# A change to a kernel

A Trainium2 kernel in Tile. Each change is traced through the code before it is run; then its result is given, and at the end why.

## The inputs

From the reference program:

~~~python
D_MODEL = 1024
BATCH = 1
SEQ = 256
DEPTH = 1
HEAD_DIM = 64
FOX_HEADS = 8
NSA_HEADS = 8
NSA_KV_GROUPS = 2
NSA_HPG = NSA_HEADS // NSA_KV_GROUPS
FOX_WIDTH = FOX_HEADS * HEAD_DIM
NSA_WIDTH = NSA_HEADS * HEAD_DIM
NSA_KV_WIDTH = NSA_KV_GROUPS * HEAD_DIM
CMP_BLOCK = 32
CMP_STRIDE = 16
SEL_BLOCK = 64
SEL_TOPN = 16
WINDOW = 512
FOX_Q_BLOCK = 128
NSA_Q_BLOCK = 64
REL_BUCKETS = 32
REL_MAX_DIST = 128
N_EXPERTS = 32
TOP_K = 4
D_EXPERT = D_MODEL
SWIGLU_LIMIT = 7.0
SWIGLU_ALPHA = 1.702
MOE_BLOCK = 256
RMS_EPS = 1e-6
NEG = -1e30
BIG = 1e9
IN_SIZES = (FOX_WIDTH, FOX_WIDTH, FOX_WIDTH, FOX_HEADS, NSA_WIDTH,
            NSA_KV_WIDTH, NSA_KV_WIDTH, NSA_KV_WIDTH, NSA_KV_WIDTH, NSA_KV_WIDTH, NSA_KV_WIDTH,
            3 * NSA_HEADS, D_MODEL, D_MODEL)
IN_WIDTH = sum(IN_SIZES)
kernel_name = "hybrid_fox_nsa_moe_block"
_drawn_inputs = setup_inputs
def setup_inputs(seed: int = 0) -> dict:
    key = jax.random.key(seed)
    ks = jax.random.split(key, 32)
    f32 = jnp.float32
    L, D, E, F = DEPTH, D_MODEL, N_EXPERTS, D_EXPERT
    def nrm(k, shape, s):
        return jax.random.normal(k, shape, f32) * s
    return {
        "x": nrm(ks[0], (BATCH, SEQ, D), 1.0),
        "c": nrm(ks[1], (BATCH, D), 1.0),
        "w_ada": nrm(ks[2], (L, D, 6 * D), 0.5 * D ** -0.5),
        "b_ada": nrm(ks[3], (L, 6 * D), 0.02),
        "g_mix_pre": 1.0 + nrm(ks[4], (L, D), 0.05),
        "g_mix_post": 1.0 + nrm(ks[5], (L, D), 0.05),
        "w_in": nrm(ks[6], (L, D, IN_WIDTH), D ** -0.5),
        "b_forget": jax.random.uniform(ks[7], (L, FOX_HEADS), f32, 3.0, 6.0),
        "pe_k": nrm(ks[8], (L, CMP_BLOCK, HEAD_DIM), 0.5),
        "pe_v": nrm(ks[9], (L, CMP_BLOCK, HEAD_DIM), 0.5),
        "w_cmp_k": nrm(ks[10], (L, CMP_BLOCK * HEAD_DIM, HEAD_DIM), (CMP_BLOCK * HEAD_DIM) ** -0.5),
        "w_cmp_v": nrm(ks[11], (L, CMP_BLOCK * HEAD_DIM, HEAD_DIM), (CMP_BLOCK * HEAD_DIM) ** -0.5),
        "w_fox_proj": nrm(ks[12], (L, FOX_WIDTH, D), FOX_WIDTH ** -0.5),
        "w_nsa_proj": nrm(ks[13], (L, NSA_WIDTH, D), NSA_WIDTH ** -0.5),
        "w_mix_out": nrm(ks[14], (L, D, D), D ** -0.5),
        "rel_bias": nrm(ks[15], (REL_BUCKETS, NSA_HEADS), 0.5),
        "g_ffn_pre": 1.0 + nrm(ks[16], (L, D), 0.05),
        "g_ffn_post": 1.0 + nrm(ks[17], (L, D), 0.05),
        "w_router": nrm(ks[18], (L, D, E), D ** -0.5),
        "b_router": nrm(ks[19], (L, E), 0.01),
        "w_gate": nrm(ks[20], (L, E, D, F), D ** -0.5),
        "b_gate": nrm(ks[21], (L, E, F), 0.01),
        "w_up": nrm(ks[22], (L, E, D, F), D ** -0.5),
        "b_up": nrm(ks[23], (L, E, F), 0.01),
        "w_down": nrm(ks[24], (L, E, F, D), F ** -0.5),
        "b_down": nrm(ks[25], (L, E, D), 0.01),
    }
def setup_inputs(seed=0):
    import zlib
    import numpy as np
    out = dict(_drawn_inputs(seed))
    spreads = {}
    factors = {'pe_k': 8.0,
     'g_ffn_post': 4.176,
     'b_router': 3.065,
     'b_gate': 8.0,
     'b_up': 8.0,
     'b_down': 8.0}
    for name, (base, spread) in spreads.items():
        noise = np.random.default_rng([zlib.crc32(name.encode()), seed]).standard_normal(out[name].shape)
        drawn = base * np.exp(spread * noise) if base else spread * noise
        out[name] = __import__('jax').numpy.asarray(drawn.astype(out[name].dtype))
    for name, factor in factors.items():
        out[name] = (out[name] * factor).astype(out[name].dtype)
    return out
~~~

## The kernel

This version passes the check below. Parts that the changes do not touch are left out, as marked.

~~~python
import math
from contextlib import ExitStack
import numpy as np
import concourse.bass as bass
import concourse.tile as tile
from concourse import mybir
from concourse._compat import with_exitstack
F32 = mybir.dt.float32
F32R = mybir.dt.float32r
BF = mybir.dt.bfloat16
I32 = mybir.dt.int32
U32 = mybir.dt.uint32
AF = mybir.ActivationFunctionType
OP = mybir.AluOpType
AX = mybir.AxisListType
ET = mybir.EngineType
S, D = 256, 1024
KT = D // 128
NE, TOPK = 32, 4
# ... lines 20 to 23 left out
SL = 32
C_ID, C_IOTA, C_SLOT, C_ES, C_NP = 0, 128, 256, 259, 291
# ... lines 26 to 28 left out
def shape_constants():
    c = np.zeros((128, C_NP), np.float32)
    f = np.zeros((128, C_NF), np.float32)
    p = np.arange(128)
    c[:, C_ID:C_ID + 128] = np.eye(128)
    f[:, C_U:C_U + 128] = p[:, None] <= p[None, :]
    f[:, C_CM + 128:C_CM + 256] = np.where(p[None, :] <= p[:, None], 0.0, NEG)
    c[:, C_IOTA:C_IOTA + 128] = p[None, :] + 1
    f[:, C_BD:C_BD + 8] = (p[:, None] // 16) == np.arange(8)[None, :]
# ... lines 38 to 44 stand in the diff
    f[:, C_FL:C_FL + 128] = np.eye(128)[::-1]
    b = np.zeros((32, 768), np.float32)
    dist = 255 - np.arange(384)
    n = np.maximum(dist, 0)
    large = 16 + (np.log(np.maximum(n, 1).astype(np.float32) / np.float32(16.0))
                  / np.float32(math.log(MAXDIST / 16)) * np.float32(16.0)).astype(np.int32)
    bucket = np.where(n < 16, n, np.minimum(large, NBUCKET - 1))
    ok = dist >= 0
    b[bucket[ok], np.arange(384)[ok]] = 1.0
    b[:8, 384:] = np.where(ok, 0.0, NEG)[None, :]
    return np.concatenate([c, f], 1), b
@with_exitstack
def block_kernel(ctx: ExitStack, tc: tile.TileContext, consts_d, buck_d, params_d, relb_d, x_d, xT_d, wada_d, win1_d, win2_d, win3_d,
                 wc_d, wfox_d, wnsa_d, wmix_d, wr_d, bias_d, wg_d, wu_d, wd_d, out_d):
    nc = tc.nc
    PS = bass.MemoryType.PSUM
    pers = ctx.enter_context(tc.tile_pool(name="pers", bufs=1, side="left"))
    pz = ctx.enter_context(tc.tile_pool(name="two", bufs=1, side="left"))
    A_BUFS, B_BUFS, C_BUFS, SPLITS = 7, 5, 3, 3
    poolA = ctx.enter_context(tc.tile_pool(name="strA", bufs=A_BUFS, side="left"))
    ring = [(poolA, "wa")] * A_BUFS
    ring_pos = [0]
    def stream(src, cut=False):
        pool, tag = ring[ring_pos[0] % len(ring)]
        ring_pos[0] += 1
        t = pool.tile([128, 2048], F32, name=tag, tag=tag, **({"bufs": SPLITS} if tag == "sp" else {}))
        n, cols = src.shape[1], src.shape[2]
# ... lines 72 to 81 left out
    fa = frA.enter_context(tc.tile_pool(name="frA", bufs=1, side="right"))
# ... lines 83 to 85 left out
    fb = frB.enter_context(tc.tile_pool(name="frB", bufs=1, side="right"))
# ... lines 87 to 96 left out
    def load_ada(v, qs=range(4)):
        for q in qs:
            ada_w[v, q] = stream(tile_of(wada_d[4 * v + q], 2))
    ada_w = {}
    buck = fb.tile([32, 768], F32, name="buck", tag="L3p", bufs=2)
# ... lines 102 to 105 left out
    for q in range(4):
        load_ada(1, (q,))
        load_ada(0, (q,))
        w = stream(tile_of(win1_d[q], 2))
        first_w.append((w[:, :, :288], w[:, :, 288:], stream(tile_of(win2_d[q], 2))))
    cstF = fa.tile([128, C_NF], F32, name="cstF")
    ucum = cstF[:, C_U:C_U + 128]
    def ps_pj(name="pj"):
        return pp.tile([128, 512], F32, name=name, tag="pj", bufs=2)
    def ps_s(name="sS"):
        return pp.tile([128, 2, 512], F32, name=name, tag="sS", bufs=2)
    def ps_t(name="pT"):
        return pp.tile([128, 512], F32, name=name, tag="pT", bufs=1)
    def ps_o(name="pO"):
        return pp.tile([128, 512], F32, name=name, tag="pO", bufs=1)
    small = pers
    def rsqrt(v, name):
        w = pers.tile([128, 4], F32, name=name)
        wi = w.bitcast(I32)
        nc.vector.tensor_scalar(w[:, 0:1], v[:, 0:1], 1.0 / D, EPS, op0=OP.mult, op1=OP.add)
        nc.vector.scalar_tensor_tensor(w[:, 0:1], v[:, 1:2], 1.0 / D, w[:, 0:1], op0=OP.mult, op1=OP.add)
# ... lines 127 to 130 left out
        for _ in range(3):
            nc.vector.tensor_scalar(t, w[:, 0:1], y, y, op0=OP.mult, op1=OP.mult)
            nc.vector.tensor_scalar(y, t, 1.5, y, op0=OP.add, op1=OP.mult)
        return y
    def square_sum(src, scr, ss):
# ... lines 136 to 142 stand in the diff
    for b in range(2):
        ps = ps_pj("cbp")
        for j in range(4):
            nc.tensor.transpose(ps[:, j * 128:(j + 1) * 128], scol[:, 4 * b + j:4 * b + j + 1].to_broadcast([128, 128]), ident)
        (nc.vector.tensor_copy if b else nc.scalar.copy)(cb_[:, b * 512:(b + 1) * 512], ps)
    xn = fc.tile([128, 4, D], F32, name="xn", tag="mg")
    xn = [xn[:, i, :] for i in range(2)]
    ss = pers.tile([128, 2, 2], F32, name="xss")
# ... lines 151 to 158 left out
    rrev = fb.tile([8, 384], F32, name="rrev", tag="p0", bufs=2)
# ... lines 160 to 162 left out
    adaT = pers.tile([128, 48], F32, name="adaT")
    def ada(v, qs=range(4)):
        for q in qs:
            for r in range(2):
                n = 8 * v + 2 * q + r
                w = ada_w[v, q][:, r, :]
                nc.vector.tensor_tensor_reduce(out=w, in0=w, in1=cb_, scale=1.0,
# ... lines 170 to 176 stand in the diff
        blk_w[BLK[i]] = [stream(tile_of(win3_d[2 * i + h], 4)) for h in range(2)]
    nc.sync.dma_start(cstF, consts_d[:, C_NP:])
    btr = stream(bass.AP(tensor=scr.tensor, offset=scr.offset, ap=[[1, 128], [384, 8], [1, 256]]))
    wc = stream(wc_d.rearrange("p (r d) -> p r d", r=32))
    wck, wcv = wc[:, 0:16, :], wc[:, 16:32, :]
    bb = pers.tile([96, 3, D], BF, name="bb")
    es3 = pers.tile([96, 32], BF, name="es3")
    nc.gpsimd.tensor_copy(es3, cst[:96, C_ES:C_ES + 32])
    bsrc = [stream(tile_of(bias_d[:, 0:2 * D], 2)), stream(tile_of(bias_d[:, 2 * D:], 1))]
    for m in range(3):
        bs = bsrc[m // 2][:96, m % 2, :]
        nc.gpsimd.tensor_copy(bb[:, m, :], bs)
        for g in (1, 2, 2):
            r = slice(32 * g, 32 * g + 32)
            nc.gpsimd.tensor_tensor(bs[r, :], bs[r, :], bb[r, m, :], op=OP.subtract)
            nc.gpsimd.tensor_copy(bb[r, m, :], bs[r, :])
    wr = fa.tile([128, KT, 32], F32, name="wr")
    nc.sync.dma_start(wr, wr_d.rearrange("p (k e) -> p k e", k=KT))
    hhi = pz.tile([128, KT, S], F32R, name="hhi", tag="hzh")
    hlo = pz.tile([128, KT, S], F32R, name="hlo", tag="hzl")
    def split(w, n, cols):
        t = pz.tile([128, 2, 1024], F32R, name="wsp", tag="sp", bufs=SPLITS)
# ... lines 199 to 201 left out
        nc.scalar.copy(hv, w)
        nc.vector.tensor_tensor(lv, w, hv.bitcast(F32), op=OP.subtract)
        return hv, lv
    def mm_T(ps, q, hv, lv):
        for k2 in range(2):
            kt = 2 * q + k2
            for ct in range(4):
                o = ps[ct // 2][:, (ct % 2) * 256:(ct % 2 + 1) * 256]
                c = slice(ct * 128, (ct + 1) * 128)
                nc.tensor.matmul(o, hv[:, k2, c], hhi[:, kt, :], start=(kt == 0 and ct % 2 == 0), stop=False,
                                 skip_group_check=True)
                nc.tensor.matmul(o, hv[:, k2, c], hlo[:, kt, :], start=False, stop=False, skip_group_check=True)
                nc.tensor.matmul(o, lv[:, k2, c], hhi[:, kt, :], start=False, stop=(kt == KT - 1),
                                 skip_group_check=True)
# ... lines 216 to 227 left out
        ps = [ps_pj("pjT") for _ in range(2)]
# ... lines 229 to 233 left out
        ps = [ps_pj("pjN") for _ in range(2)]
# ... lines 235 to 348 left out
        def f(b, ps):
            nc.scalar.mul(dst[:, 2 * b:2 * b + 2, :], ps, 0.125)
        return f
    def ev_copy(dst):
        def f(b, ps):
            nc.vector.tensor_copy(dst[:, 2 * b:2 * b + 2, :], ps)
# ... lines 355 to 376 left out
    nc.vector.tensor_reduce(mc, lc, axis=AX.X, op=OP.max)
    nc.vector.tensor_tensor(lc, lc, mc[:, :, None].to_broadcast([128, 16, 16]), op=OP.subtract)
    nc.scalar.activation(lc, lc, AF.Exp)
    nc.vector.tensor_reduce(mc, lc, axis=AX.X, op=OP.add)
# ... lines 381 to 422 left out
    def attend(L, v, ops, first, last):
# ... lines 424 to 427 left out
        p0 = fb.tile([128, 2, 256], F32, name="p0", tag="p0", bufs=2)
# ... lines 429 to 434 left out
        for g in range(2):
            nc.tensor.matmul(ops[64 * g:64 * g + 64, 0:256], v(g, 0), p0[:, g, :], start=first, stop=False,
                             skip_group_check=True)
        for g in range(2):
            nc.tensor.matmul(ops[64 * g:64 * g + 64, 128:256], v(g, 1), p1[:, g, :], start=False, stop=last,
                             skip_group_check=True)
# ... lines 441 to 443 left out
    def nsa_pair(j):
        ops = ps_o("nO")
        nc.tensor.matmul(ops[:, :S], vbd[:, 2 * j:2 * j + 2, :].rearrange("p g d -> p (g d)"), pcT, start=True, stop=False,
                         skip_group_check=True)
# ... lines 448 to 454 left out
    def fox_pair(j):
        def decay(sps):
            for g in range(2):
                h = 2 * j + g
                for i, o, n in ((1, 0, 256), (0, 256, 128)):
                    nc.tensor.matmul(sps[:, g, o:o + n], hsn[:, h:h + 1].to_broadcast([128, 128]), XC[:, 0:n],
                                     start=False, stop=False, skip_group_check=True)
                    nc.tensor.matmul(sps[:, g, o:o + n], XC[:, i * 128:(i + 1) * 128],
                                     hs[:, h:h + 1].to_broadcast([128, n]), start=False, stop=True,
                                     skip_group_check=True)
# ... lines 465 to 471 left out
    def ev_mg(c):
        def f(b, ps):
            (nc.scalar.copy if b else nc.vector.tensor_copy)(mg[:, 4 * c + 2 * b:4 * c + 2 * b + 2, :], ps)
# ... lines 475 to 478 left out
    load_ada(2)
    load_blk(4)
    load_ada(4)
    load_blk(5)
    load_ada(3)
    load_blk(6)
    xT = stream(tile_of(xT_d, KT))
# ... lines 486 to 489 left out
    def ev_fv(i, ps):
        (nc.scalar.copy if i else nc.vector.tensor_copy)(vf[:, i, :], ps)
    proj_N(blk_w["fv"], ev_fv)
    nsa_pair(3)
    for c in range(4):
        fox_pair(c)
        proj_T(blk_w[("mf0", "mf1", "mn0", "mn1")[c]], ev_mg(c))
        if c < 3:
            ada((2, 4, 3)[c])
    frB.close()
    poolB = ctx.enter_context(tc.tile_pool(name="strB", bufs=B_BUFS, side="left", reuse_waits="tile"))
# ... lines 501 to 503 left out
        return tile_of(w[k0 // 2], 2)
    w_fox = [stream(rows_src(wfox_d, 2 * a, 2)) for a in range(2)]
    w_nsa = [stream(rows_src(wnsa_d, 2 * a, 2)) for a in range(2)]
    w_mix = [stream(rows_src(wmix_d, 2 * a, 2)) for a in range(4)]
    nc.scalar.activation(mg[:, 0:8, :], mg[:, 0:8, :], AF.Sigmoid)
# ... lines 509 to 515 stand in the diff
    nc.vector.tensor_tensor(a2, a2, par[:, P_GFPRE:P_GFPRE + 8], op=OP.mult)
    G1 = fa.tile([128, D], F32, name="G1")
    for b in range(2):
        pt = ps_t("gT")
        for k in range(4):
            nc.tensor.transpose(pt[:, k * 128:(k + 1) * 128],
                                gp1[:, 4 * b + k:4 * b + k + 1].to_broadcast([128, 128]), ident)
        nc.scalar.copy(G1[:, b * 512:(b + 1) * 512], pt)
    zt = {}
    for half in range(2):
        for br, ws in (("f", w_fox), ("n", w_nsa)):
            ps = ps_s("oP")
            for a in range(2):
                hv, lv = split(ws[a][:, :, half * 512:(half + 1) * 512], 2, 512)
                for k2 in range(2):
                    j = 2 * a + k2
                    for ct in range(4):
                        o = ps[:, ct // 2, (ct % 2) * 256:(ct % 2 + 1) * 256]
                        c = slice(ct * 128, (ct + 1) * 128)
                        nc.tensor.matmul(o, hv[:, k2, c], y_hi[br][:, j, :], start=(j == 0 and ct % 2 == 0), stop=False,
                                         skip_group_check=True)
                        nc.tensor.matmul(o, hv[:, k2, c], y_lo[br][:, j, :], start=False, stop=False,
                                         skip_group_check=True)
                        nc.tensor.matmul(o, lv[:, k2, c], y_hi[br][:, j, :], start=False, stop=(j == 3),
                                         skip_group_check=True)
            for b in range(2):
# ... lines 542 to 545 left out
                else:
                    nc.vector.tensor_tensor(mg[:, 8 + n0:10 + n0, :], src, mg[:, 8 + n0:10 + n0, :], op=OP.mult)
                    nc.vector.tensor_tensor(mg[:, n0:n0 + 2, :], mg[:, n0:n0 + 2, :], mg[:, 8 + n0:10 + n0, :], op=OP.add)
                    nc.scalar.copy(zhi[:, n0:n0 + 2, :], mg[:, n0:n0 + 2, :])
                    nc.vector.tensor_tensor(zlo[:, n0:n0 + 2, :], mg[:, n0:n0 + 2, :], zhi.bitcast(F32)[:, n0:n0 + 2, :],
                                            op=OP.subtract)
    wr2 = fa.tile([128, KT, 32], F32, name="wr2")
    nc.vector.tensor_tensor(wr2, wr, a2[:, :, None].to_broadcast([128, KT, 32]), op=OP.mult)
    prc = ps_t("rc")
    for kk in range(2):
        for g in range(4):
# ... lines 557 to 567 stand in the diff
        for g in range(4):
            nc.tensor.transpose(pt[:, g * 128:(g + 1) * 128], src[:, g * 128:(g + 1) * 128], ident)
        nc.scalar.copy(buf, pt)
        for g in range(4):
            nc.tensor.matmul(acc[32 * g:32 * g + 32, i * 128:(i + 1) * 128], wr2[:, 4 * h + g, :],
                             buf[:, g * 128:(g + 1) * 128], start=(h == 0 and i == 0), stop=(h == 1),
                             skip_group_check=True, tile_position=(0, 32 * g))
    def gather_groups(acc, pool, name):
        rpart = pool.tile([128, S], F32, name=name)
        nc.scalar.copy(rpart, acc[:, :S])
# ... lines 578 to 582 left out
    frD = ctx.enter_context(ExitStack())
    fd = frD.enter_context(tc.tile_pool(name="frD", bufs=1, side="right", reuse_waits="tile"))
    prx = ps_t("rX")
    for h in range(2):
# ... lines 587 to 593 stand in the diff
    poolC = ctx.enter_context(tc.tile_pool(name="strC", bufs=C_BUFS, side="left", reuse_waits="tile"))
    frE = ctx.enter_context(ExitStack())
    fe = frE.enter_context(tc.tile_pool(name="frE", bufs=1, side="right", reuse_waits="tile"))
    mx = [ps_s("mix") for _ in range(2)]
    mgs = [fe.tile([128, 2, 512], F32, name=f"mgs{h}") for h in range(2)]
    ss = pers.tile([128, 2, 2], F32, name="mss")
    prm = ps_t("rM")
    for h in range(2):
        parts = {}
        for a, i in [(0, 0), (0, 1), (1, 0), (1, 1), (2, 0), (3, 0), (2, 1), (3, 1)]:
# ... lines 604 to 606 left out
            with ExitStack() as order:
                if (a, i) == (2, 1):
                    order.enter_context(tc.issue_after(last.ins))
                for k2 in range(2):
                    kt = 2 * a + k2
                    t = slice(i * 128, (i + 1) * 128)
                    nc.tensor.matmul(mx[i][:, h, :], zhi[:, kt, t], hv[:, k2, :], start=(kt == 0), stop=False)
                    nc.tensor.matmul(mx[i][:, h, :], zlo[:, kt, t], hv[:, k2, :], start=False, stop=False)
                    last = nc.tensor.matmul(mx[i][:, h, :], zhi[:, kt, t], lv[:, k2, :], start=False,
                                            stop=(kt == KT - 1))
# ... lines 617 to 619 left out
        for i in range(2):
            route(mgs[h][:, i, :], h, i, fe.tile([128, 512], F32, name="mTc", tag="mTc", bufs=2), prm)
    r1 = [rsqrt(ss[:, i], f"mrs{i}") for i in range(2)]
    prl = gather_groups(prm, fe, "rMp")
    ss2 = pers.tile([128, 2, 2], F32, name="yss")
    for i in range(2):
        for b in range(2):
            c = slice(b * 512, (b + 1) * 512)
            nc.vector.scalar_tensor_tensor(xt[:, i, c], mgs[b][:, i, :], r1[i], xt[:, i, c], op0=OP.mult, op1=OP.add)
            square_sum(xt[:, i, c], ps_pj("sq"), ss2[:, i, b:b + 1])
    for i in range(2):
# ... lines 631 to 637 stand in the diff
    i8 = pers.tile([128, 2, 8], U32, name="i8")
    for i in range(2):
        nc.vector.max(v8[:, i, :], lg[:, i, :])
        nc.vector.max_index(i8[:, i, :], v8[:, i, :], lg[:, i, :])
# ... lines 642 to 649 stand in the diff
    nc.vector.tensor_reduce(M, oh, axis=AX.X, op=OP.add)
    nc.vector.tensor_copy(Mb, M)
    ub = fe.tile([128, 2, 128], BF, name="ub")
    nc.vector.tensor_copy(ub[:, 0, :], ucum)
    nc.vector.tensor_copy(ub[:, 1, :], ones)
    pq = ps_t("pq")
    nc.tensor.matmul(pq[:, 0:32], ub[:, 0, :], Mb[:, 0, :], start=True, stop=True)
    nc.tensor.matmul(pq[:, 32:64], ub[:, 1, :], Mb[:, 0, :], start=True, stop=False)
    nc.tensor.matmul(pq[:, 32:64], ub[:, 0, :], Mb[:, 1, :], start=False, stop=True)
    nc.tensor.matmul(pq[:, 64:96], ub[:, 1, :], Mb[:, 0, :], start=True, stop=False)
    nc.tensor.matmul(pq[:, 64:96], ub[:, 1, :], Mb[:, 1, :], start=False, stop=True)
    pos = pers.tile([128, 2, 32], F32, name="pos")
# ... lines 662 to 667 stand in the diff
    nc.vector.tensor_copy(cmax, cmaxf)
    frE.close()
    frA.close()
    frP.close()
# ... lines 672 to 674 left out
    mo = ctx.enter_context(tc.tile_pool(name="moe", bufs=1, side="right", reuse_waits="tile"))
    pm = ctx.enter_context(tc.tile_pool(name="psM", bufs=1, space=PS))
    res = {}
    def new_yacc():
        res["y"] = pz.tile([128, 2, D], F32, name="yacc", tag="hzh")
        nc.gpsimd.memset(res["y"], 0.0)
    def ps_w(name="pw"):
        return pm.tile([128, 512], F32, name=name, tag="pw", bufs=4)
    def ps_x(name="px"):
        return pm.tile([128, 512], F32, name=name, tag="px", bufs=2)
    def ps_c(name="pcc"):
        return pm.tile([128, 512], F32, name=name, tag="pcc", bufs=2)
    def gather(ohs, xg):
        n = ohs.shape[2]
        for b in range(2):
            ps = ps_x("gx")
            for k in range(4):
                kt = 4 * b + k
                for i in range(2):
                    pe = nc.tensor.matmul(ps[:, k * n:(k + 1) * n], xt[:, i, kt * 128:(kt + 1) * 128], ohs[:, i],
                                          start=(i == 0), stop=(i == 1))
            for k in range(4):
                kt = 4 * b + k
                src = ps[:, k * n:(k + 1) * n]
                if k % 2:
                    act_ = nc.scalar.activation(xg[:, kt, :], src, AF.Identity, bias=SH2[:, kt:kt + 1],
                                                scale=a2[:, kt:kt + 1])
                else:
                    dve = nc.vector.tensor_scalar(xg[:, kt, :], src, a2[:, kt:kt + 1], SH2[:, kt:kt + 1], op0=OP.mult,
                                                  op1=OP.add)
        return pe, act_, dve
    def glu(gps, act):
        n = act.shape[1]
        nc.vector.tensor_scalar(act, gps, LIMIT, None, op0=OP.min)
        sgm = mo.tile([128, 512], F32, name="sgm", tag="sgm")[:, :n]
        nc.scalar.activation(sgm, act, AF.Sigmoid, scale=ALPHA)
        nc.vector.tensor_tensor(act, act, sgm, op=OP.mult)
    def lift(ups, act):
        nc.vector.tensor_scalar(ups, ups, -LIMIT, LIMIT, op0=OP.max, op1=OP.min)
        nc.vector.scalar_tensor_tensor(act, ups, 1.0, act, op0=OP.add, op1=OP.mult)
    def weigh(dps, wsl, hi, lo):
        nc.scalar.activation(hi, dps, AF.Copy, scale=wsl)
        nc.vector.scalar_tensor_tensor(lo, dps, wsl, hi.bitcast(F32), op0=OP.mult, op1=OP.subtract)
    def add_slots(ps, ys, st, i, h, start, stop):
        for n in range(2):
            nc.tensor.matmul(ps, st[:, i * 128:(i + 1) * 128], ys[n][:, h * 512:(h + 1) * 512],
                             start=(start and n == 0), stop=(stop and n == 1))
    def combine(ys, st):
        for i in range(2):
            for h in range(2):
                cps = ps_c("cc")
                add_slots(cps, ys, st, i, h, True, True)
                dst = res["y"][:, i, h * 512:(h + 1) * 512]
                nc.vector.tensor_tensor(dst, cps, dst, op=OP.add)
    def slots(st, e, n, col, shift):
        pb_ = ps_x("pb")
        k = 128 // n
        for d in range(n):
            nc.tensor.matmul(pb_[d * k:(d + 1) * k, :], es3[:, e + d:e + d + 1].to_broadcast([96, k]), rw, start=True,
                             stop=True, skip_group_check=True, tile_position=(0, d * k))
        src = pb_[:, 0:S]
        ids = cst[:, C_SLOT + col:C_SLOT + col + 1]
        if shift:
            nc.vector.tensor_scalar(st, src, -float(shift), ids, op0=OP.add, op1=OP.is_equal)
        else:
            nc.vector.tensor_scalar(st, src, ids, None, op0=OP.is_equal)
        wsl = mo.tile([128, 1], F32, name="wsl", tag=f"wsl{n}")
        wst = mo.tile([128, S], F32, name="wst", tag="sgm")
        nc.vector.tensor_tensor_reduce(out=wst, in0=st.bitcast(F32), in1=pb_[:, S:2 * S], scale=1.0, scalar=0.0,
                                       op0=OP.mult, op1=OP.add, accum_out=wsl)
        return wsl
    def onehot(oh, e, first, n):
        for i in range(2):
            src = pos[:, i, e:e + 1]
            if first:
                pc_ = mo.tile([128, 1], F32, name="posc", tag="posc", bufs=2)
                nc.vector.tensor_scalar(pc_, src, -float(first), None, op0=OP.add)
                src = pc_
            nc.vector.tensor_scalar(oh[:, i, :], iota1[:, :n], src, r2[i], op0=OP.is_equal, op1=OP.mult)
    def turn(act, aT):
        n = act.shape[1]
        pt = ps_x("aTp")
        for b in range(n // 128):
# ... lines 758 to 772 stand in the diff
                             start=True, stop=False)
        for kt in range(KT):
            rows = w(kt)
# ... lines 776 to 789 stand in the diff
        t = pz.tile([128, 2, D], F32, name="w" + tag, tag=tag)
# ... lines 791 to 870 stand in the diff
                t = mo.tile([128, D], F32, name="wrow", tag="xg")
                nc.sync.dma_start(t, w[e][kt // 2][:, kt % 2 * D:(kt % 2 + 1) * D])
                return t
            return f
        with tc.If(nc.values_load(cmax, min_val=0, max_val=S) > 128, preferred_fallthrough_block=False):
            for e in range(NE):
                r_e = nc.values_load(cnt[0:1, e:e + 1], min_val=0, max_val=S)
                with tc.If(r_e > 128, preferred_fallthrough_block=False):
                    o1 = mo.tile([128, 2, 128], F32, name="oh1", tag="oh1")
                    onehot(o1, e, 128, 128)
                    x1 = big("xg1").rearrange("p (k s) -> p k s", k=KT)
                    a = pz.tile([128, 2, D], F32, name="acto", tag="hzl")[:, 0, :]
                    gather(o1, x1)
                    ps = [ps_w() for _ in range(2)]
                    products_128(ps, e, 0, lambda kt: x1[:, kt, :], rows_of(wg_d, e))
                    for h in range(2):
                        glu(ps[h], a[:, h * 512:(h + 1) * 512])
                    ps = [ps_w() for _ in range(2)]
                    products_128(ps, e, 1, lambda kt: x1[:, kt, :], rows_of(wu_d, e))
                    for h in range(2):
                        lift(ps[h], a[:, h * 512:(h + 1) * 512])
                    aT = big("aT")
                    for h in range(2):
                        turn(a[:, h * 512:(h + 1) * 512], aT[:, h * 512:(h + 1) * 512])
                    ps = [ps_w() for _ in range(2)]
                    products_128(ps, e, 2, lambda kt: aT[:, kt * 128:(kt + 1) * 128], rows_of(wd_d, e))
                    st = new_st()
                    wsl = slots(st, e, 1, 2, 128)
                    ys = new_ys()
# ... lines 900 to 906 stand in the diff
    nc.scalar.activation(s4, e4, AF.Sigmoid, scale=-1.0)
    nc.scalar.activation(e4, e4, AF.Sigmoid)
    nc.vector.reciprocal(s4, s4)
    nc.vector.tensor_tensor(e4, e4, s4, op=OP.mult)
    den = pers.tile([128, 2], F32, name="den")
# ... lines 912 to 918 stand in the diff
                                f8[:, i, None, 0:4].to_broadcast([128, 32, 4]), op=OP.is_equal)
        nc.vector.tensor_tensor(oh[:, i], oh[:, i], e4[:, i, None, :].to_broadcast([128, 32, 4]), op=OP.mult)
    nc.vector.tensor_reduce(W[:, :, 0, :], oh, axis=AX.X, op=OP.add)
    for g in (1, 2):
        nc.vector.tensor_copy(W[:, :, g, :], W[:, :, 0, :])
    pqt = ps_x("pqT")
    for i in range(2):
        nc.tensor.transpose(pqt[:32, i * 128:(i + 1) * 128], pos[:, i, :], ident)
        nc.tensor.transpose(pqt[:96, S + i * 128:S + (i + 1) * 128], W[:, i, :, :].rearrange("p g e -> p (g e)"), ident)
    rw = mo.tile([96, 2 * S], BF, name="rw")
    nc.gpsimd.memset(rw, 0.0)
    nc.vector.tensor_copy(rw[:32, 0:S], pqt[:32, 0:S])
    wT = mo.tile([96, S], F32, name="wT", tag="sgm")
    nc.vector.tensor_copy(wT, pqt[:96, S:2 * S])
    nc.vector.tensor_copy(rw[:, S:2 * S], wT)
    for g in (1, 2, 2):
        r = slice(32 * g, 32 * g + 32)
# ... lines 936 to 950 stand in the diff
                for k in range(4):
# ... lines 952 to 988 stand in the diff
    ys = split_slots(y4, wsl4)
    for (i, h), ps in sorted(total.items(), key=lambda x: x[0][1]):
        add_slots(ps, ys, st4, i, h, False, True)
    ss = pers.tile([128, 2, 2], F32, name="oss")
    yg = [poolA.tile([128, D], F32, name="yg", tag="wa") for i in range(2)]
    for i in range(2):
        sq = poolA.tile([128, D], F32, name="osq", tag="wa")
        for h in range(2):
            c = slice(h * 512, (h + 1) * 512)
# ... lines 998 to 1000 left out
    for i in range(2):
        for h in range(2):
            c = slice(h * 512, (h + 1) * 512)
            nc.vector.scalar_tensor_tensor(xt[:, i, c], yg[i][:, c], r[i], xt[:, i, c], op0=OP.mult, op1=OP.add)
            nc.sync.dma_start(out_d[i * 128:(i + 1) * 128, c], xt[:, i, c])
def kernel(**inputs):
    import concourse.bacc as _bacc
    from concourse.bass_utils import run_bass_kernel_spmd as _run
    a = {k: np.asarray(v) for k, v in inputs.items()}
    f = lambda n: np.ascontiguousarray(a[n][0])
    col = lambda v: np.ascontiguousarray(v.reshape(-1, 128).T)
    rep = lambda v: np.broadcast_to(v.reshape(1, -1), (128, v.size))
    def pe(v):
        w = v.reshape(16, 2, 64).transpose(2, 1, 0).reshape(64, 32)
        return np.concatenate([w, w], 0)
    c, b = shape_constants()
    params = np.concatenate([col(a["c"][0]), col(a["b_ada"][0]), col(a["g_mix_pre"][0]), col(a["g_mix_post"][0]),
                             col(a["g_ffn_pre"][0]), col(a["g_ffn_post"][0]), pe(a["pe_k"][0]), pe(a["pe_v"][0]),
# ... lines 1019 to 1036 left out
    arrays = {
# ... lines 1038 to 1044 left out
        "biases": np.tile(np.concatenate([a["b_gate"][0], a["b_up"][0], a["b_down"][0]], 1), (4, 1)),
# ... lines 1046 to 1058 left out
~~~

## The check

Each version is built for the chip and then run in the instruction-level simulator with its race detector on. The run must end, and the outputs must be finite and agree with the reference within bounds. A version can fail by a data race, a semaphore race, a deadlock, NaN or inf, wrong values, a read of memory that it has not written, or a refusal by the build. The simulator fills memory that was never written with NaN and refuses most reads of bytes that still belong to an earlier tile. Tile gives a tile its slot at its first write; tiles of one tag take their slots in the order in which the code first writes them, while other ready work may be reordered; a deadlock over slots is found when the kernel is built.

## Change 1, to the kernel above

~~~diff
--- before.py
+++ after.py
@@ -38,7 +38,7 @@
     f[:, C_RV] = p >= 31
     f[:, C_RV + 1] = 1.0
     c[:, C_SLOT] = p % 32 + 1
-    c[:, C_SLOT + 1] = np.where(p < 128 - SL, p + SL + 1, -1)
+    c[:, C_SLOT + 1] = p % 32 + SL + 1
     c[:, C_SLOT + 2] = p + 1
     f[:, C_HS:C_HS + 8] = ((p[:, None] % 32) == np.arange(8)[None, :]) & (p[:, None] < 96)
     c[:, C_ES:C_ES + 32] = (p[:, None] % 32) == np.arange(32)[None, :]
@@ -136,7 +136,7 @@
         nc.scalar.activation(scr, src, AF.Square, accum_out=ss)
     ones = fa.tile([128, 128], F32, name="ones")
     nc.gpsimd.memset(ones, 1.0)
-    scol = pers.tile([128, 8], F32, name="scol")
+    scol = fa.tile([128, 8], F32, name="scol")
     nc.scalar.activation(scol, par[:, P_C:P_C + 8], AF.Sigmoid)
     nc.vector.tensor_tensor(scol, par[:, P_C:P_C + 8], scol, op=OP.mult)
     cb_ = pers.tile([128, D], F32, name="cbc")
@@ -170,7 +170,7 @@
                                                scalar=par[:, P_BADA + n:P_BADA + n + 1], op0=OP.mult, op1=OP.add,
                                                accum_out=adaT[:, n:n + 1])
     SH1, SC1, GA1, SH2, SC2, GA2 = (adaT[:, 8 * i:8 * i + 8] for i in range(6))
-    a1 = pers.tile([128, KT], F32, name="a1")
+    a1 = fa.tile([128, KT], F32, name="a1")
     BLK = ["fk", "fq", "fv", "mf0", "mf1", "mn0", "mn1"]
     blk_w = {}
     def load_blk(i):
@@ -509,7 +509,7 @@
     nc.scalar.activation(mg[:, 8:16, :], mg[:, 8:16, :], AF.Sigmoid)
     zhi = pz.tile([128, KT, S], F32R, name="zhi", tag="hzh")
     zlo = pz.tile([128, KT, S], F32R, name="zlo", tag="hzl")
-    gp1 = pers.tile([128, KT], F32, name="gp1")
+    gp1 = fa.tile([128, KT], F32, name="gp1")
     nc.vector.tensor_tensor(gp1, GA1, par[:, P_GPOST:P_GPOST + 8], op=OP.mult)
     a2 = pers.tile([128, KT], F32, name="a2")
     nc.vector.tensor_scalar(a2, SC2, 1.0, None, op0=OP.add)
@@ -557,11 +557,11 @@
             kt = 4 * kk + g
             nc.tensor.matmul(prc[32 * g:32 * g + 32, 0:1], wr[:, kt, :], SH2[:, kt:kt + 1], start=(kk == 0),
                              stop=(kk == 1), tile_position=(0, 32 * g))
-    rcs = pers.tile([128, 1], F32, name="rcs")
+    rcs = fa.tile([128, 1], F32, name="rcs")
     nc.vector.tensor_copy(rcs, prc[:, 0:1])
     prc = ps_t("rc2")
     nc.tensor.matmul(prc[:, 0:32], rcs.to_broadcast([128, 128]), cst[:, C_ES:C_ES + 32], start=True, stop=True)
-    rcb = pers.tile([128, 32], F32, name="rcb")
+    rcb = fa.tile([128, 32], F32, name="rcb")
     nc.vector.tensor_tensor(rcb, prc[:, 0:32], par[:, P_BR:P_BR + 32], op=OP.add)
     def route(src, h, i, buf, acc):
         pt = ps_pj("nT")
@@ -587,7 +587,7 @@
         for g in range(4):
             nc.tensor.matmul(prx[32 * g:32 * g + 32, :S], wr2[:, 4 * h + g, :], xT[:, 4 * h + g, :], start=(h == 0),
                              stop=(h == 1), tile_position=(0, 32 * g))
-    xlg = pers.tile([128, 2, 32], F32, name="xlg")
+    xlg = fa.tile([128, 2, 32], F32, name="xlg")
     nc.vector.tensor_copy(xlg.rearrange("p i e -> p (i e)"), gather_groups(prx, fd, "rXp")[:, 0:64])
     frD.close()
     frC.close()
@@ -631,7 +631,7 @@
         nc.vector.scalar_tensor_tensor(xlg[:, i, :], prl[:, i * 32:i * 32 + 32], r1[i], xlg[:, i, :], op0=OP.mult,
                                        op1=OP.add)
     r2 = [rsqrt(ss2[:, i], f"yrs{i}") for i in range(2)]
-    lg = pers.tile([128, 2, 32], F32, name="lg")
+    lg = fe.tile([128, 2, 32], F32, name="lg")
     for i in range(2):
         nc.vector.scalar_tensor_tensor(lg[:, i, :], xlg[:, i, :], r2[i], rcb, op0=OP.mult, op1=OP.add)
     v8 = pers.tile([128, 2, 8], F32, name="v8")
@@ -642,8 +642,8 @@
     f8 = pers.tile([128, 2, 8], F32, name="f8")
     nc.vector.tensor_scalar(f8, i8, 1.0, None, op0=OP.add)
     oh = fe.tile([128, 2, 32, 4], F32, name="oh")
-    M = pers.tile([128, 2, 32], F32, name="M")
-    Mb = pers.tile([128, 2, 32], BF, name="Mb")
+    M = fe.tile([128, 2, 32], F32, name="M")
+    Mb = fe.tile([128, 2, 32], BF, name="Mb")
     for i in range(2):
         nc.vector.tensor_tensor(oh[:, i], cst[:, C_IOTA:C_IOTA + 32][:, :, None].to_broadcast([128, 32, 4]),
                                 f8[:, i, None, 0:4].to_broadcast([128, 32, 4]), op=OP.is_equal)
@@ -662,6 +662,10 @@
     nc.vector.tensor_tensor(pos, pq[:, :64].rearrange("p (i e) -> p i e", i=2), M, op=OP.mult)
     cnt = pers.tile([1, 32], I32, name="cnt")
     nc.vector.tensor_copy(cnt, pq[0:1, 64:96])
+    gmaxf = pers.tile([1, NE // 4], F32, name="gmaxf")
+    nc.vector.tensor_reduce(gmaxf, pq[0:1, 64:96].rearrange("p (g d) -> p g d", d=4), axis=AX.X, op=OP.max)
+    gmax = pers.tile([1, NE // 4], I32, name="gmax")
+    nc.vector.tensor_copy(gmax, gmaxf)
     cmaxf = pers.tile([1, 1], F32, name="cmaxf")
     nc.vector.tensor_reduce(cmaxf, pq[0:1, 64:96], axis=AX.X, op=OP.max)
     cmax = pers.tile([1, 1], I32, name="cmax")
@@ -758,15 +762,16 @@
             nc.tensor.transpose(pt[:, b * 128:(b + 1) * 128], act[:, b * 128:(b + 1) * 128], ident)
         nc.scalar.copy(aT[:, 0:n], pt[:, 0:n])
     Q = D // 4
-    def products(ps, e, m, lhs, w):
-        for r in range(4):
-            nc.tensor.matmul(ps[r * SL:(r + 1) * SL, :Q], es3[:, e:e + 1].to_broadcast([96, SL]),
-                             bb[:, m, r * Q:(r + 1) * Q], start=True, stop=False, skip_group_check=True,
-                             tile_position=(0, r * SL))
+    def products(ps, e, m, lhs, w, reps):
+        M, N = 128 // reps, D // reps
+        for r in range(reps):
+            nc.tensor.matmul(ps[r * M:(r + 1) * M, :N], es3[:, e:e + 1].to_broadcast([96, M]),
+                             bb[:, m, r * N:(r + 1) * N], start=True, stop=False, skip_group_check=True,
+                             tile_position=(0, r * M))
         for kt in range(KT):
-            for r in range(4):
-                nc.tensor.matmul(ps[r * SL:(r + 1) * SL, :Q], lhs(kt), w[kt // 2][:, kt % 2, r * Q:(r + 1) * Q],
-                                 start=False, stop=(kt == KT - 1), skip_group_check=True, tile_position=(0, r * SL))
+            for r in range(reps):
+                nc.tensor.matmul(ps[r * M:(r + 1) * M, :N], lhs(kt), w[kt // 2][:, kt % 2, r * N:(r + 1) * N],
+                                 start=False, stop=(kt == KT - 1), skip_group_check=True, tile_position=(0, r * M))
     def products_128(ps, e, m, lhs, w):
         for h in range(2):
             nc.tensor.matmul(ps[h], es3[:, e:e + 1].to_broadcast([96, 128]), bb[:, m, h * 512:(h + 1) * 512],
@@ -776,14 +781,14 @@
             for h in range(2):
                 nc.tensor.matmul(ps[h], lhs(kt), rows[:, h * 512:(h + 1) * 512], start=False, stop=(kt == KT - 1))
     engs = [ET.PE, ET.Activation, ET.DVE]
-    xg, rv, act, wts = {}, {}, {}, {}
+    xg, rv, gv = {}, {}, {}
     def load_w(w, e):
         if (w.name, e) in ahead:
             return ahead.pop((w.name, e))
         return [stream(rows_src(w[e], 2 * a, 2), cut=w is wd_d and e == NE - 1 and a == 3) for a in range(4)]
     first = [stream(rows_src(wg_d[0], 2 * a, 2)) for a in (2, 3)]
     ahead = {}
-    for w, e in ((wu_d, 0), (wg_d, 1), (wu_d, 1), (wd_d, 0)):
+    for w, e in ((wu_d, 0), (wd_d, 0), (wg_d, 1), (wu_d, 1)):
         ahead[w.name, e] = load_w(w, e)
     two = []
     for a, tag in enumerate(("hzh", "hzl")):
@@ -791,80 +796,67 @@
         nc.sync.dma_start(t, rows_src(wg_d[0], 2 * a, 2))
         two.append(t)
     ahead[wg_d.name, 0] = two + first
-    def gather4(e):
-        o4 = mo.tile([128, 2, 128], F32, name="oh1", tag="oh1")
-        for d in range(4):
-            onehot(o4[:, :, d * SL:(d + 1) * SL], e + d, 0, SL)
-        x4 = mo.tile([128, KT, 128], F32, name="xg4", tag="xg")
-        last = gather(o4, x4)
+    def gather_pair(e):
+        o2 = mo.tile([128, 2, 128], F32, name="oh1", tag="oh1")
+        for d in range(2):
+            onehot(o2[:, :, d * 2 * SL:(d + 1) * 2 * SL], e + d, 0, 2 * SL)
+        x2 = mo.tile([128, KT, 128], F32, name="xg2", tag="xg")
+        last = gather(o2, x2)
         with ExitStack() as order:
             for ins in last:
                 order.enter_context(tc.issue_after(ins.ins))
-            for d in range(4):
-                xg[e + d] = x4[:, :, d * SL:(d + 1) * SL]
+            for d in range(2):
+                xg[e + d] = x2[:, :, d * 2 * SL:(d + 1) * 2 * SL]
                 rv[e + d] = nc.values_load(cnt[0:1, e + d:e + d + 1], engines=engs)
+            if e % 4 == 0:
+                gv[e // 4] = nc.values_load(gmax[0:1, e // 4:e // 4 + 1], engines=engs)
     def big(name):
         return mo.tile([128, D], F32, name=name, tag="big")
     def new_ys():
         t = pz.tile([128, 2, D], F32R, name="ys", tag="hzl")
         return [t[:, n, :] for n in range(2)]
-    def new_st(tag="st"):
+    def new_st(tag="oh1"):
         return mo.tile([128, S], F32R, name="st", tag=tag)
-    def rest(e, f):
-        with tc.If(rv[e] > SL, preferred_fallthrough_block=False):
-            f(1)
+    def longer(e, second, rest):
+        with tc.If(rv[e] > SL, preferred_fallthrough_block=True):
+            second()
             with tc.If(rv[e] > 2 * SL, preferred_fallthrough_block=False):
-                f(2)
-                with tc.If(rv[e] > 3 * SL, preferred_fallthrough_block=False):
-                    f(3)
-    def gate(e, x, w, a):
+                rest()
+    def lhs_of(x):
+        return lambda kt: x[:, kt, :]
+    def lhs_turned(aT, reps):
+        n = D // reps
+        av = aT[:, 0:n].rearrange("p (b r s) -> p b r s", b=n // 128, r=reps)
+        return lambda kt: av[:, kt % (n // 128), kt // (n // 128), :]
+    def gate(e, x, w, a, reps=4):
         ps = ps_w()
-        products(ps, e, 0, lambda kt: x[:, kt, :], w)
-        glu(ps[:, :Q], a)
-    def up(e, x, w, a):
+        products(ps, e, 0, lhs_of(x), w, reps)
+        for c in range(0, D // reps, Q):
+            glu(ps[:, c:c + Q], a[:, c:c + Q])
+    def up(e, x, w, a, reps=4):
         ps = ps_w()
-        products(ps, e, 1, lambda kt: x[:, kt, :], w)
-        lift(ps[:, :Q], a)
-    def down(e, a, w, y, p0):
-        aT = mo.tile([128, Q], F32, name="aT", tag="aT", bufs=2)
+        products(ps, e, 1, lhs_of(x), w, reps)
+        lift(ps[:, :D // reps], a)
+    def down(e, a, w, y, reps=4):
+        n, k = D // reps, 128 // reps
+        aT = mo.tile([128, n], F32, name="aT", tag="aT" if reps == 4 else "big")
         turn(a, aT)
-        av = aT.rearrange("p (b r s) -> p b r s", b=2, r=4)
         ps = ps_w()
-        products(ps, e, 2, lambda kt: av[:, kt % 2, kt // 2, :], w)
-        for r in range(4):
-            (nc.scalar.copy if r % 2 else nc.vector.tensor_copy)(y[p0:p0 + SL, r * Q:(r + 1) * Q],
-                                                                 ps[r * SL:(r + 1) * SL, :Q])
+        products(ps, e, 2, lhs_turned(aT, reps), w, reps)
+        if y is None:
+            y = big("y3")
+        for r in range(reps):
+            (nc.scalar.copy if r % 2 else nc.vector.tensor_copy)(y[0:k, r * n:(r + 1) * n],
+                                                                 ps[r * k:(r + 1) * k, :n])
+        return y
     def split_slots(y, wsl):
         ys = new_ys()
+        n = y.shape[0]
+        ys = [v[:n] for v in ys]
         for h in range(2):
             c = slice(h * 512, (h + 1) * 512)
-            weigh(y[:, c], wsl, ys[0][:, c], ys[1][:, c])
+            weigh(y[:, c], wsl[:n], ys[0][:, c], ys[1][:, c])
         return ys
-    def rest_front(e, wg, wu):
-        a3 = mo.tile([128, 3, Q], F32, name="act3", tag="act3")
-        xr = mo.tile([128, KT, 96], F32, name="xr", tag="big")
-        def f(c):
-            if c == 1:
-                o3 = mo.tile([128, 2, 96], F32, name="oh3", tag="oh1")
-                onehot(o3, e, SL, 96)
-                gather(o3, xr)
-            x, a = xr[:, :, (c - 1) * SL:c * SL], a3[:, c - 1, :]
-            gate(e, x, wg, a)
-            up(e, x, wu, a)
-        rest(e, f)
-        return a3
-    def rest_back(e, a3, wd):
-        with tc.If(rv[e] > SL, preferred_fallthrough_block=False):
-            y = big("y3")
-            nc.vector.memset(y, 0.0)
-            st = new_st()
-            wsl = slots(st, e, 1, 1, 0)
-            down(e, a3[:, 0, :], wd, y, 0)
-            with tc.If(rv[e] > 2 * SL, preferred_fallthrough_block=False):
-                down(e, a3[:, 1, :], wd, y, SL)
-                with tc.If(rv[e] > 3 * SL, preferred_fallthrough_block=False):
-                    down(e, a3[:, 2, :], wd, y, 2 * SL)
-            combine(split_slots(y, wsl), st)
     def overflow():
         def rows_of(w, e):
             def f(kt):
@@ -900,7 +892,7 @@
                     for h in range(2):
                         weigh(ps[h], wsl, ys[0][:, h * 512:(h + 1) * 512], ys[1][:, h * 512:(h + 1) * 512])
                     combine(ys, st)
-    gather4(0)
+    gather_pair(0)
     e4 = pers.tile([128, 2, 4], F32, name="e4")
     s4 = pers.tile([128, 2, 4], F32, name="s4")
     nc.vector.tensor_tensor(e4, v8[:, :, 0:4], v8[:, :, 0:1].to_broadcast([128, 2, 4]), op=OP.subtract)
@@ -912,7 +904,7 @@
     nc.vector.tensor_reduce(den, e4, axis=AX.X, op=OP.add)
     nc.vector.reciprocal(den, den)
     nc.vector.tensor_tensor(e4, e4, den[:, :, None].to_broadcast([128, 2, 4]), op=OP.mult)
-    W = mo.tile([128, 2, 3, 32], F32, name="W", tag="act3")
+    W = mo.tile([128, 2, 3, 32], F32, name="W", tag="act2")
     oh = mo.tile([128, 2, 32, 4], F32, name="ohW", tag="oh1")
     for i in range(2):
         nc.vector.tensor_tensor(oh[:, i], cst[:, C_IOTA:C_IOTA + 32][:, :, None].to_broadcast([128, 32, 4]),
@@ -936,15 +928,41 @@
         nc.vector.tensor_tensor(wT[r, :], wT[r, :], rw[r, S:2 * S], op=OP.subtract)
         nc.vector.tensor_copy(rw[r, S:2 * S], wT[r, :])
     gp2 = pers.tile([128, KT], F32, name="gp2")
-    done, wu = None, {}
-    for e in range(NE + 1):
+    y4 = mo.tile([128, D], F32, name="y4")
+    y4b = mo.tile([128, D], F32, name="y4b")
+    nc.gpsimd.memset(y4b, 0.0)
+    done = None
+    for e in range(NE):
+        g, q = e // 4, e % 4
+        rows = slice(SL * q, SL * q + SL)
         if NE - 10 < e < NE - 1 and e % 2 == 0:
-            q = (e - NE + 8) // 2
-            load_ada(5, (q,))
-            ada(5, (q,))
+            load_ada(5, ((e - NE + 8) // 2,))
+            ada(5, ((e - NE + 8) // 2,))
         if e == NE - 1:
             nc.vector.tensor_tensor(gp2, GA2, par[:, P_GFPOST:P_GFPOST + 8], op=OP.mult)
-        if e == NE:
+        w = load_w(wg_d, e)
+        a, a1, a2_ = (mo.tile([128, n], F32, name=nm, tag=nm) for nm, n in (("act", Q), ("act1", Q), ("act2", 2 * Q)))
+        x, xr = xg[e], mo.tile([128, KT, 2 * SL], F32, name="xr", tag="big")
+        gate(e, x[:, :, 0:SL], w, a)
+        if e == 0:
+            new_yacc()
+        def gate_rest():
+            o3 = mo.tile([128, 2, 2 * SL], F32, name="oh3", tag="oh1")
+            onehot(o3, e, 2 * SL, 2 * SL)
+            gather(o3, xr)
+            gate(e, xr, w, a2_, 2)
+        longer(e, lambda: gate(e, x[:, :, SL:2 * SL], w, a1), gate_rest)
+        w = load_w(wu_d, e)
+        up(e, x[:, :, 0:SL], w, a)
+        if done is not None:
+            combine(*done)
+            done = None
+        longer(e, lambda: up(e, x[:, :, SL:2 * SL], w, a1), lambda: up(e, xr, w, a2_, 2))
+        if e % 2 == 1 and e + 1 < NE:
+            gather_pair(e + 1)
+        w = load_w(wd_d, e)
+        if e == NE - 1:
+            overflow()
             G2 = mo.tile([128, D], F32, name="G2", tag="xg")
             for b in range(2):
                 pt = ps_x("gT2")
@@ -952,37 +970,23 @@
                     nc.tensor.transpose(pt[:, k * 128:(k + 1) * 128],
                                         gp2[:, 4 * b + k:4 * b + k + 1].to_broadcast([128, 128]), ident)
                 nc.scalar.copy(G2[:, b * 512:(b + 1) * 512], pt)
-        if e < NE:
-            wg = load_w(wg_d, e)
-            a = mo.tile([128, Q], F32, name="act", tag="act", bufs=2)
-            gate(e, xg[e], wg, a)
-            if e == 0:
-                new_yacc()
-            if done is not None:
-                combine(*done)
-                done = None
-            wu = load_w(wu_d, e)
-            up(e, xg[e], wu, a)
-            if e % 4 == 3 and e + 1 < NE:
-                gather4(e + 1)
-            act[e] = a
-        if e:
-            w = load_w(wd_d, e - 1)
-            if e == NE - 1:
-                ahead[wd_d.name, e] = load_w(wd_d, e)
-                overflow()
-            p = e - 1
-            if p % 4 == 0:
-                y4 = mo.tile([128, D], F32, name="y4", tag="y4")
-            if p % 4 == 1:
-                st4 = new_st("st4")
-                wsl4 = slots(st4, p - 1, 4, 0, 0)
-            down(p, act[p], w, y4, SL * (p % 4))
-            rest_back(p, act3, w)
-            if p % 4 == 3 and p < NE - 1:
+        if q == 0:
+            st4 = new_st("st4")
+            wsl4 = slots(st4, e, 4, 0, 0)
+        down(e, a, w, y4[rows])
+        def down_rest():
+            y = down(e, a2_, w, None, 2)
+            st = new_st()
+            wsl = slots(st, e, 1, 2, 2 * SL)
+            combine(split_slots(y[0:2 * SL], wsl), st[0:2 * SL])
+        longer(e, lambda: down(e, a1, w, y4b[rows]), down_rest)
+        if q == 3:
+            with tc.If(gv[g] > SL, preferred_fallthrough_block=True):
+                st = new_st()
+                wsl = slots(st, e - 3, 4, 1, 0)
+                combine(split_slots(y4b, wsl), st)
+            if e < NE - 1:
                 done = split_slots(y4, wsl4), st4
-        if e < NE:
-            act3 = rest_front(e, wg, wu)
     total = {(i, h): (ps_w if h else ps_c)("tot") for i in range(2) for h in range(2)}
     for (i, h), ps in total.items():
         nc.tensor.matmul(ps, ident, res["y"][:, i, h * 512:(h + 1) * 512], start=True, stop=False)
~~~

### Trace

1. Hunks in the diff's order.
 - `C_SLOT + 1` becomes `p % 32 + SL + 1`, so all 128 rows hold 33..64, repeated four times.
 - `scol`, `a1`, `gp1`, `rcs`, `rcb`, `xlg` move from `pers` to `fa`; `lg`, `M`, `Mb` move to `fe`.
 - `gmaxf`/`gmax` [1, 8] are added, from `pq[0:1, 64:96]`.
 - `products` gets `reps` (4: 32 rows by 256 columns; 2: 64 rows by 512 columns).
 - The preload order becomes wg0, wu0, wd0, wg1, wu1.
 - `gather_pair` (64 slots, two experts, tags `oh1` and `xg`) replaces `gather4`; `gv` holds group maxima.
 - `new_st` defaults to tag `oh1`. `longer`, `lhs_turned` and a new `down` replace `rest`, `rest_front` and `rest_back`. `split_slots` takes the row count from `y`.
 - `W` moves to tag `act2`.
 - The expert loop is rewritten: `y4b` (zeroed once), tags `act`, `act1`, `act2`, and at q == 3 an If on `gv[g] > SL` with its own `slots` call of n = 4.

2. Moved small tiles. `xlg` and `rcb` are last read where `lg` is formed, before `frE.close()` and `frA.close()`. `lg`, `M` and `Mb` are read by the maxima, `pos` and the `pq` matmuls, also before those closes. `gp1` is read for `G1`. `a1` is later rebound in the loop; `gather` reads `a2`, not `a1` or `a2_`, so the modulation scale is not disturbed. Some uses of `a1` lie in left-out lines; the printed reads of `scol` are early.

3. `gmax`. `pq[0:1, 64:96]` is written by two matmuls and holds the counts. `.rearrange("p (g d) -> p g d", d=4)` reduced over X yields 8 values for `gmaxf` [1, 8]. VectorE may read PSUM, one tensor input. The copy into I32 precedes `values_load` in `gather_pair`. Counts fit exactly in fp32.

4. `products` with reps = 2. M = 64, N = 512: `ps[64:128, :512]` is one full 2 KiB bank at column tile 64. Its writer on rows 0..63 covers quadrants 0 and 1, the other quadrants 2 and 3, so by the Trainium skill's PSUM page each `start=True` clears only its own quadrants. The bias slice `bb[:, m, r * 512:...]` is within 1024. Legal and numerically the same sum.

5. Turning. For reps = 2, n = 512 and `act` [128, 512] holds rows r*64+s. The four transposes put column block b at `aT[:, b*128 + r*64 + s]`; kt = 5 gives b = 1, r = 1, which is feature 512 + 128. That equals kt*128 = 640. For reps = 4, kt = 5 gives b = 1, r = 2: 2*256 + 128 = 640. Both agree.

6. Slots. First 32: ids p%32+1. Second 32: ids p%32+33. Rest: `onehot(o3, e, 64, 64)` gives positions 65..128, and `slots(st, e, 1, 2, 64)` compares pos−64 with p+1; only `st[0:64]` and `wsl[:64]` are used. Past 128, `overflow` handles it. Does stale `y4b` from an earlier group harm? An expert with at most 32 tokens has no position in 33..64, so its `st` rows and weight are zero, and `y4b` is finite after the memset. Closed.

7. `yacc`. At e = 0 `new_yacc()` writes tag `hzh` while `two[0]` is still read by the second gate inside `longer`. Can that cycle? The gate in that If needs nothing from `yacc`; the memset on GpSimd can come after it, and the first `combine` follows. The wait is one-directional, so it closes.

8. Tags `big`, `oh1`, `xg`. `xr` is last read in `up`'s rest; then `aT`, then `y3` take `big`, each written after the former's last reader is traced (`y3` is filled from `ps` after the products read `aT`). `o3`, the pair's `o2`, and `st` use `oh1` one after another; each `st` is consumed by its `combine` before the next. `x2` is replaced only after `up` of the odd expert. None holds two at once.

9. `wsl`. `slots` does `mo.tile([128, 1], F32, name="wsl", tag=f"wsl{n}")` with no `bufs`, and `mo` has `bufs=1`. For n = 1 the tag is `wsl1`, for n = 4 `wsl4`. How many n = 4 tiles live together? Group 0, e = 0, q = 0: `wsl4 = slots(st4, e, 4, 0, 0)` writes tile A into the only `wsl4` slot. e = 1 and 2 write no `wsl4`. e = 3, q = 3: inside `tc.If(gv[g] > SL...)`, `wsl = slots(st, e - 3, 4, 1, 0)` first writes tile B with the same tag. After the If stands `done = split_slots(y4, wsl4), st4`, whose four `weigh` halves read tile A. So B's write through `accum_out=wsl` needs A's release, and A's release needs reads traced after B.

10. Could reordering move A's reads ahead of the If? The outer `split_slots` writes a new `ys` of tag `hzl` in `pz`, `bufs=1`. The inner `split_slots(y4b, wsl)` also writes a `ys` of tag `hzl`, and it comes first in code. Tiles of one tag are first written in code order, so the outer `ys` waits for the inner `ys`, the inner `weigh` that writes it reads B, B waits for A, and A waits for the outer `weigh`. This closes a cycle: B → outer weigh → outer ys → inner ys → B. Unlike step 7, nothing breaks it.

11. Does the old code show the same pair? There, `rest_back` called `slots(st, e, 1, 1, 0)`, tag `wsl1`, so only one `wsl4` was alive from p%4 == 1 to the split at p%4 == 3. The hunk changes n to 4 in the second call, and the tag line is unchanged. The last group, e = 31, has the same order, with the outer split after the loop. The instructions in the If are traced whatever the runtime counts, so the cycle does not depend on data.

12. Remaining: net `mo` growth is small (`y4b` 4 KiB and `act1` 1 KiB added, `act2` 2 KiB, against `act3` 3 KiB, `st` 1 KiB and single rather than double `act` and `aT` given up). Weight streams are requested in the order in which they are consumed: wg, wu, wd per expert.

13. Forecast: arithmetic and addressing hold, but the single `wsl4` slot is asked for twice while its first tile still has a later reader, certain on every schedule. The build should report a deadlock over slots.

Verdict before the run: it deadlocks (chance of passing: 4 in 100).

### Result

The version deadlocked.

~~~text
DeadlockException: Deadlock detected!
Tile wsl_4564 (needed by I-4556, BassTileConditionalBlock from kernel.py::984) is waiting for a slot of tag 'wsl4' of pool 'moe' (bufs=1); all of that tag's slots are held by wsl_3057.
Tile wc_5203 (needed by I-5204, InstDMACopy from kernel.py::77) is waiting for a slot of tag 'wc' (without tag= or offset=, a tile's tag is its name) of pool 'strC' (bufs=3); all of that tag's slots are held by wc_4593, wc_5199, wc_5201.
Tile wa_5205 (needed by I-5206, InstDMACopy from kernel.py::77) is waiting for a slot of tag 'wa' (without tag= or offset=, a tile's tag is its name) of pool 'strA' (bufs=7); all of that tag's slots are held by wa_4595, wa_4597, wa_4880, wa_5043, wa_5045, wa_5047, wa_5049.
Tile wb_5352 (needed by I-5353, InstDMACopy from kernel.py::77) is waiting for a slot of tag 'wb' (without tag= or offset=, a tile's tag is its name) of pool 'strB' (bufs=5); all of that tag's slots are held by wb_4599, wb_4749, wb_4874, wb_4876, wb_4878.
Tile sp_5356 (needed by I-5357, InstDMACopy from kernel.py::77) is waiting for a slot of tag 'sp' (without tag= or offset=, a tile's tag is its name) of pool 'two' (bufs=3); all of that tag's slots are held by sp_4751, sp_4753, sp_4755.
If the tiles on a line above must be live at the same time, raise bufs= for their tag or give some of them another tag.
  line 1059, in kernel: with tile.TileContext(nc) as tc:
~~~

## Trying a fix

Steps 9 to 11 found this fault. `wsl_3057` is the `wsl4` from `slots(st4, e, 4, 0, 0)`, and `wsl_4564` is the one in the q == 3 If, before `split_slots(y4, wsl4)` has read the first; `moe` gives the tag `bufs=1`. The second must leave the first's slot.

~~~diff
--- before.py
+++ after.py
@@ -743,5 +743,5 @@
         else:
             nc.vector.tensor_scalar(st, src, ids, None, op0=OP.is_equal)
-        wsl = mo.tile([128, 1], F32, name="wsl", tag=f"wsl{n}")
+        wsl = mo.tile([128, 1], F32, name="wsl", tag=f"wsl{min(col, 1)}")
         wst = mo.tile([128, S], F32, name="wst", tag="sgm")
         nc.vector.tensor_tensor_reduce(out=wst, in0=st.bitcast(F32), in1=pb_[:, S:2 * S], scale=1.0, scalar=0.0,
~~~

Column 0 alone takes `wsl0`, so its tile can live across the q == 3 If. Columns 1 and 2 share `wsl1`, and each of those tiles is read by its `weigh` calls before the next is written. The pool keeps two such tags, so no space is added. The waits on `wa`, `wb`, `wc` and `sp` should follow from the blocked conditional. What remains is a fault hidden behind the build, in registers, races or values of the rewritten loop. Chance of passing: 80 in 100.

The patched version passed the check.

The run confirms that separating the group tile's slot from the others ends the deadlock, and that nothing hidden behind it fails the check; it does not test each branch for other inputs, and the patched version was not run on a chip. The patch cures the fault and keeps the whole change. It gives up only separate slots for columns 1 and 2, whose tiles are used one after another. Nothing else in the printed code had to change for the check to pass.

## Why change 1 failed

A tile keeps its slot until its last traced reader is done, and with `bufs=1` a later tile of the tag cannot be written before that. The tag came from `n` alone, which does not tell the column 0 tile, alive across the If, from the column 1 tile inside it. Before the change the calls that fell within the first tile's life had n = 1, so the name happened to separate them.

On a chip. The build stops while the instructions are being ordered, so no program exists and nothing reaches a chip.

The trace in hindsight. The forecast was right. Step 9 decided it by asking how many n = 4 tiles live together, and step 10 closed the escape through reordering. Step 2 noted that some uses of `a1` are left out. The patched version passed with only the tag changed, so the slot orders that steps 7 and 8 accept can be scheduled, and the values meet the bounds on the check's inputs, in line with step 6.

To carry over. When a change adds a second call of a helper that allocates under a computed tag, work out the tag of each call and check whether, with every slot of the tag held, an earlier tile still has a reader that the code writes after the later tile's first write. If so, ask whether that reader can be scheduled ahead of that write; where it cannot, as step 10 shows here, the build deadlocks.
